# A change to a kernel

A Trainium2 kernel in Tile. Each change is traced through the code before it is run; then its result is given, and at the end why.

## The inputs

From the reference program:

~~~python
D_MODEL = 1024
BATCH = 1
SEQ = 512
DEPTH = 2
HEAD_DIM = 64
MIX_WIDTH = D_MODEL
N_HEADS_DIL = (MIX_WIDTH // 2) // HEAD_DIM
DIL_CONFIGS = ((128, 1), (512, 4), (2048, 16))
N_HEADS_MLA = (MIX_WIDTH // 2) // HEAD_DIM
MLA_NOPE = HEAD_DIM
MLA_ROPE = HEAD_DIM // 2
MLA_V = HEAD_DIM
Q_LORA = D_MODEL // 4
KV_LORA = D_MODEL // 8
D_FF = 4 * D_MODEL
ROPE_THETA = 10000.0
EPS = 1e-6
Q_BLOCK = 128
NEG_INF = -1e30
IN_SPLITS = (N_HEADS_DIL * HEAD_DIM, N_HEADS_DIL * HEAD_DIM, N_HEADS_DIL * HEAD_DIM, Q_LORA, KV_LORA, MLA_ROPE)
W_IN_COLS = sum(IN_SPLITS)
kernel_name = 'hybrid_dilated_mla_adaln_encoder'
_drawn_inputs = setup_inputs
def setup_inputs(seed: int = 0) -> dict:
    key = jax.random.key(seed)
    k = jax.random.split(key, 21)
    Ld = DEPTH
    f32 = jnp.float32
    def nrm(i, shape, fan_in, mult=1.0):
        return jax.random.normal(k[i], shape, f32) * (mult * fan_in ** -0.5)
    def gain(i, shape):
        return 1.0 + 0.02 * jax.random.normal(k[i], shape, f32)
    x = jax.random.normal(k[0], (BATCH, SEQ, D_MODEL), f32)
    c = jax.random.normal(k[1], (BATCH, D_MODEL), f32)
    offs = jax.random.randint(k[2], (BATCH, 1), 0, 1024, dtype=jnp.int32)
    positions = jnp.arange(SEQ, dtype=jnp.int32)[None, :] + offs
    return {
        'x': x,
        'c': c,
        'positions': positions,
        'w_mod': nrm(3, (Ld, D_MODEL, 6 * D_MODEL), D_MODEL, 0.5),
        'b_mod': 0.01 * jax.random.normal(k[4], (Ld, 6 * D_MODEL), f32),
        'g_norm_mix': gain(5, (Ld, D_MODEL)),
        'w_in': nrm(6, (Ld, D_MODEL, W_IN_COLS), D_MODEL),
        'g_q_dil': gain(7, (Ld, HEAD_DIM)),
        'g_k_dil': gain(8, (Ld, HEAD_DIM)),
        'g_cq': gain(9, (Ld, Q_LORA)),
        'w_q_up': nrm(10, (Ld, Q_LORA, N_HEADS_MLA * (MLA_NOPE + MLA_ROPE)), Q_LORA),
        'g_ckv': gain(11, (Ld, KV_LORA)),
        'w_kv_up': nrm(12, (Ld, KV_LORA, N_HEADS_MLA * (MLA_NOPE + MLA_V)), KV_LORA),
        'g_q_nope': gain(13, (Ld, MLA_NOPE)),
        'g_q_rope': gain(14, (Ld, MLA_ROPE)),
        'g_k_nope': gain(15, (Ld, MLA_NOPE)),
        'g_k_rope': gain(16, (Ld, MLA_ROPE)),
        'w_out': nrm(17, (Ld, MIX_WIDTH, D_MODEL), MIX_WIDTH),
        'g_norm_mlp': gain(18, (Ld, D_MODEL)),
        'w_mlp_in': nrm(19, (Ld, D_MODEL, D_FF), D_MODEL),
        'w_mlp_out': nrm(20, (Ld, D_FF, D_MODEL), D_FF),
    }
def setup_inputs(seed=0):
    import zlib
    import numpy as np
    out = dict(_drawn_inputs(seed))
    spreads = {}
    factors = {'g_norm_mix': 8.0,
     'g_q_dil': 8.0,
     'g_k_dil': 8.0,
     'g_cq': 8.0,
     'g_ckv': 8.0,
     'g_q_nope': 8.0,
     'g_q_rope': 8.0,
     'g_k_nope': 8.0,
     'g_k_rope': 8.0,
     'g_norm_mlp': 4.457}
    for name, (base, spread) in spreads.items():
        noise = np.random.default_rng([zlib.crc32(name.encode()), seed]).standard_normal(out[name].shape)
        drawn = base * np.exp(spread * noise) if base else spread * noise
        out[name] = jnp.asarray(drawn.astype(out[name].dtype))
    for name, factor in factors.items():
        out[name] = (out[name] * factor).astype(out[name].dtype)
    return out
~~~

## The kernel

This version passes the check below. Parts that the changes do not touch are left out, as marked.

~~~python
import math
from contextlib import ExitStack
import numpy as np
import concourse.bass as bass
import concourse.tile as tile
from concourse import mybir
from concourse._compat import with_exitstack
F32 = mybir.dt.float32
F32R = mybir.dt.float32r
I32 = mybir.dt.int32
AF = mybir.ActivationFunctionType
OP = mybir.AluOpType
AX = mybir.AxisListType
L = 2
D = 1024
S = 512
H = 8
EPS = 1e-6
NQ, NR = 64, 32
W_C = 416
CFGS = ((128, 1), (512, 4), (2048, 16))
SLOPES = [2.0 ** (-8.0 * (h + 1) / H) for h in range(H)]
C_BMOD, C_GMIX, C_GMLP, C_GQD, C_GKD, C_GCQ, C_GCKV, C_GQN, C_GKN, N_COL = 0, 48, 56, 64, 65, 66, 68, 69, 70, 71
@with_exitstack
def trunk(ctx: ExitStack, tc: tile.TileContext, a):
    nc = tc.nc
    V, A, G, T, SY = nc.vector, nc.scalar, nc.gpsimd, nc.tensor, nc.sync
    const = ctx.enter_context(tc.tile_pool(name="const", bufs=1))
    pool = ctx.enter_context(tc.tile_pool(name="pool", bufs=1))
    psum = ctx.enter_context(tc.tile_pool(name="psum", bufs=1, space=bass.MemoryType.PSUM))
    dram = ctx.enter_context(tc.tile_pool(name="dram", bufs=1, space=bass.MemoryType.DRAM))
    uid = [0]
# ... lines 33 to 43 stand in the diff
        return pool.tile([128, n], F32, tag="st", bufs=BUFS["st"], name=nm(name))
    def ps(tag, shape=(128, 512)):
        return psum.tile(list(shape), F32, tag=tag, bufs=BUFS[tag], name=nm(tag))
    def f(ap):
        return ap.bitcast(F32)
    def rot(i):
        return const.tile([128, 4, 2, 16], F32, tag=f"rot{i}", name=nm("rot"))
    def col(n, name):
        return const.tile([128, n], F32, name=nm(name))
    posc = const.tile([128, 4], I32, name="posc")
    SY.dma_start(posc, a["pos"].rearrange("(t p) -> p t", p=128))
    cs = col(8, "cs")
    SY.dma_start(cs, a["c"].rearrange("(p k) -> p k", k=8))
    inv = col(16, "inv")
    SY.dma_start(inv, bass.AP(tensor=a["inv"].tensor, offset=a["inv"].offset, ap=[[0, 128], [1, 16]]))
    pf = col(4, "pf")
    V.tensor_copy(pf, posc)
    ang = const.tile([128, 4, 16], F32, name="ang")
    for t in range(4):
        V.tensor_scalar(ang[:, t], inv, pf[:, t:t + 1], None, op0=OP.mult)
    kf = const.tile([128, 4, 16], F32, name="kf")
    V.tensor_scalar(kf, ang, 1.0 / (2 * math.pi), 12582912.0, op0=OP.mult, op1=OP.add)
    V.tensor_scalar(kf, kf, 12582912.0, None, op0=OP.subtract)
# ... lines 67 to 69 left out
    for cc in (c1, c2, c3):
        V.scalar_tensor_tensor(ang, kf, -cc, ang, op0=OP.mult, op1=OP.add)
# ... lines 72 to 74 left out
    V.tensor_scalar(kf, kf, -1.0, math.pi / 2, op0=OP.mult, op1=OP.add)
    sin = const.tile([128, 4, 16], F32, name="sin")
    cos = const.tile([128, 4, 16], F32, name="cos")
    A.activation(sin, ang, AF.Sin)
    A.activation(cos, kf, AF.Sin)
    pre = A.preload_act_table_set("natural_log_exp_and_others")
    tc.keep_in_program_order(pre)
    ctx.enter_context(tc.issue_after(pre.ins))
    e = small(8)
    A.activation(e, cs, AF.Exp, scale=-1.0)
    V.tensor_scalar(e, e, 1.0, None, op0=OP.add)
    V.reciprocal(e, e)
    V.tensor_tensor(cs, cs, e, op=OP.mult)
    csd = dram.tile([128, 8], F32, name="csd")
    SY.dma_start(csd, cs)
    cb = const.tile([128, D], F32, name="cb")
    csr = csd.rearrange("p k -> (p k)")
    SY.dma_start(cb, bass.AP(tensor=csr.tensor, offset=csr.offset, ap=[[0, 128], [1, D]]))
    modc = [col(48, f"mod{l}") for l in range(L)]
    cols = [col(N_COL, f"cols{l}") for l in range(L)]
# ... lines 95 to 101 stand in the diff
        V.tensor_tensor(modc[l][:, i0:i1], modc[l][:, i0:i1], cols[l][:, C_BMOD + i0:C_BMOD + i1], op=OP.add)
    amix = [col(8, f"am{l}") for l in range(L)]
    amlp = [col(8, f"al{l}") for l in range(L)]
    def mod_norm(l, second, early=False):
        b0 = 24 * second
        for i in range(16):
            mod_block(l, b0 + i, early)
        mod_done(l, b0, b0 + 16)
        dst = (amlp if second else amix)[l]
        g0 = C_GMLP if second else C_GMIX
        V.scalar_tensor_tensor(dst, modc[l][:, b0 + 8:b0 + 16], 1.0, cols[l][:, g0:g0 + 8],
                               op0=OP.add, op1=OP.mult)
    def mod_gate(l, second):
        b0 = 24 * second + 16
        for i in range(8):
            mod_block(l, b0 + i)
        mod_done(l, b0, b0 + 8)
    xT = [const.tile([128, S], F32, name=f"x{j}") for j in range(8)]
    for j in range(8):
        SY.dma_start(xT[j], a["xT"][j])
    ident = const.tile([128, 128], F32, name="ident")
    ones = const.tile([128, 128], F32, name="ones")
    SY.dma_start(ident, a["ident"])
    V.memset(ones, 1.0)
    mod_norm(0, 0, True)
    def rsqrt_tiny(v, n):
        y, t = small(n), small(n)
        A.activation(t, v, AF.Ln)
        A.activation(y, t, AF.Exp, scale=-0.5)
        V.tensor_tensor(t, v, y, op=OP.mult)
        V.scalar_tensor_tensor(t, t, -0.5, y, op0=OP.mult, op1=OP.mult)
        V.scalar_tensor_tensor(y, t, 1.5, y, op0=OP.add, op1=OP.mult)
        return y
    def load_split(src, n, shape=None, hi_eng=None, lo_eng=None):
        raw = pool.tile([128, 1024], F32, tag="raw", bufs=BUFS["raw"], name=nm("raw"))[:, :n]
        hi = pool.tile([128, 1024], F32R, tag="wh", bufs=BUFS["wh"], name=nm("wh"))[:, :n]
        lo = pool.tile([128, 1024], F32R, tag="wl", bufs=BUFS["wl"], name=nm("wl"))[:, :n]
        SY.dma_start(raw, src)
        A.activation(hi, raw, AF.Copy)
        (lo_eng or G).tensor_tensor(lo, raw, f(hi), op=OP.subtract)
        return hi, lo
    def mm3(out, sh, sl, mh, ml, first, last):
        T.matmul(out, sh, mh, start=first, stop=False)
        T.matmul(out, sl, mh, start=False, stop=False)
# ... lines 146 to 152 stand in the diff
            else:
                sq = s2([128, 256])
                A.activation(sq, xT[j][:, hf], AF.Square)
# ... lines 156 to 162 stand in the diff
        V.tensor_tensor(t, v, y, op=OP.mult)
# ... lines 164 to 170 stand in the diff
            V.scalar_tensor_tensor(lo, u, b_[:, j:j + 1], f(hi), op0=OP.add, op1=OP.subtract)
# ... lines 172 to 197 stand in the diff
            V.scalar_tensor_tensor(d, d, -1.0, d, op0=OP.mult, op1=OP.max)
            for h in range(8):
# ... lines 200 to 244 stand in the diff
    for l in range(L):
# ... lines 246 to 341 stand in the diff
            C = rot(2 * is_k)
            Sn = rot(2 * is_k + 1)
            ga = g[:, 0:16].rearrange("p (o d) -> p o d", o=1).to_broadcast([128, 4, 16])
            gb = g[:, 16:32].rearrange("p (o d) -> p o d", o=1).to_broadcast([128, 4, 16])
            V.tensor_tensor(C[:, :, 0], cos, ga, op=OP.mult)
            V.tensor_tensor(C[:, :, 1], cos, gb, op=OP.mult)
            V.tensor_tensor(Sn[:, :, 0], sin, gb, op=OP.mult)
# ... lines 349 to 462 stand in the diff
            V.scalar_tensor_tensor(xT[j][:, hf], p, gt[:, j:j + 1], xT[j][:, hf], op0=OP.mult, op1=OP.add)
        def out_tile(half, jj):
            hi, lo = load_split(a["wout"][l, half, jj], 1024)
            return (hi.rearrange("p (j k m) -> p j k m", j=2, k=4), lo.rearrange("p (j k m) -> p j k m", j=2, k=4))
        for jj in range(4):
            wh, wl = out_tile(0, jj)
            for j2 in range(2):
                p = ps("mm")
                for k in range(4):
                    mm3(p, wh[:, j2, k], wl[:, j2, k], OT[k][:, 0], OT[k][:, 1], k == 0, k == 3)
                add_x(2 * jj + j2, slice(0, S), p, gt1)
        mod_norm(l, 1)
        h2h, h2l = new_h()
        wo = [out_tile(1, jj) for jj in range(4)]
        for hf in HALF:
            for j in range(8):
                wh, wl = wo[j // 2]
                p = ps("mm")[:, :256]
                for k in range(4):
                    mm3(p, wh[:, j % 2, k], wl[:, j % 2, k], OT[4 + k][:, 0, hf], OT[4 + k][:, 1, hf], k == 0, k == 3)
                add_x(j, hf, p, gt1)
            norm(hf, amlp[l], modc[l][:, 24:32], h2h, h2l)
        mod_gate(l, 1)
        gt2 = modc[l][:, 40:48]
        if l + 1 < L:
            mod_norm(l + 1, 0)
# ... lines 489 to 495 stand in the diff
            V.tensor_tensor(r2[:, 1, hf], q, f(r2[:, 0, hf]), op=OP.subtract)
        def w1_tile(i):
            return tuple(t.rearrange("p (k m) -> p k m", k=8) for t in load_split(a["w1"][l, i], 1024))
        R2 = {}
        def mlp1(i, hf, w):
            n = hf.stop - hf.start
            p = ps("mm")[:, :n]
            for k in range(8):
                mm3(p, w[0][:, k], w[1][:, k], hx(h2h, k, hf.start, hf.stop), hx(h2l, k, hf.start, hf.stop), k == 0, k == 7)
            mlp1_post(p, hf, R2[i])
        FULL = slice(0, S)
# ... lines 507 to 513 stand in the diff
                    for i in range(4):
                        mlp1(i, hf, ws[i])
                rest = range(4, 8)
            else:
                rest = rng
            for i in rest:
                mlp1(i, FULL, w1_tile(i))
            if grp[1] - grp[0] == 8:
                for j in range(8):
                    w = tuple(t.rearrange("p (k m) -> p k m", k=8) for t in load_split(a["w2a"][l, grp[0] // 8, j], 1024))
                    p = ps("mm")
                    for k in range(8):
                        r2 = R2[grp[0] + k]
                        mm3(p, w[0][:, k], w[1][:, k], r2[:, 0], r2[:, 1], k == 0, k == 7)
                    add_x(j, FULL, p, gt2)
            else:
                gi = (grp[0] - 24) // 4
                ws = []
                for hf in ((FULL,) if gi == 0 else HALF):
                    n = hf.stop - hf.start
                    for j in range(8):
                        if j % 2 == 0 and len(ws) < 4:
                            ws.append(tuple(t.rearrange("p (j k m) -> p j k m", j=2, k=4)
                                            for t in load_split(a["w2b"][l, gi, j // 2], 1024)))
                        w = ws[j // 2]
                        p = ps("mm")[:, :n]
                        for k in range(4):
                            r2 = R2[grp[0] + k]
                            mm3(p, w[0][:, j % 2, k], w[1][:, j % 2, k], r2[:, 0, hf], r2[:, 1, hf], k == 0, k == 3)
                        add_x(j, hf, p, gt2)
                        if gi == 1 and l == L - 1:
                            SY.dma_start(a["out"][j][:, hf], xT[j][:, hf])
                    if gi == 1 and l + 1 < L:
                        norm(hf, amix[l + 1], modc[l + 1][:, 0:8], hh, hl)
def _layout(i):
    g = {k: np.ascontiguousarray(np.asarray(v)) for k, v in i.items()}
    ct = np.ascontiguousarray
    f32 = np.float32
    r = {}
    r["xT"] = ct(g["x"][0].T).reshape(8, 128, S)
    r["c"] = g["c"][0]
    r["pos"] = g["positions"][0]
    r["wmod"] = ct(g["w_mod"].transpose(0, 2, 1)).reshape(L, 48, 128, D)
    def cols(v):
        return v.reshape(L, -1, 128).transpose(0, 2, 1)
    def pad(v):
        return np.concatenate([v, np.zeros((L, 128 - v.shape[1]), f32)], 1)[:, :, None]
    def twice(v):
        return np.concatenate([v, v], 1)[:, :, None]
    r["cols"] = ct(np.concatenate([
# ... lines 564 to 573 stand in the diff
    w2 = g["w_mlp_out"]
    r["w2a"] = ct(w2[:, :3072].reshape(L, 3, 8, 128, 8, 128).transpose(0, 1, 4, 3, 2, 5)).reshape(L, 3, 8, 128, 1024)
    r["w2b"] = ct(w2[:, 3072:].reshape(L, 2, 4, 128, 4, 2, 128).transpose(0, 1, 4, 3, 5, 2, 6)).reshape(L, 2, 4, 128, 1024)
    r["ident"] = np.eye(128, dtype=f32)
    rel = np.abs(np.arange(S)[:, None] - np.arange(S)[None, :])
    n = sum(((rel % d == 0) & (rel // d <= wd // (2 * d))).astype(int) for wd, d in CFGS)
    r["lnc"] = np.where(n > 0, -np.log(np.maximum(n, 1)), 1e30).astype(f32).reshape(4, 128, S)
    r["inv"] = (np.float32(10000.0) ** (-np.arange(16, dtype=f32) / np.float32(16))).astype(f32)
    return r
def kernel(**inputs):
# ... lines 584 to 587 left out
    for name, v in _layout(inputs).items():
        arrays[f"in_{name}_dram"] = v
        aps[name] = nc.dram_tensor(f"in_{name}_dram", v.shape, mybir.dt.from_np(v.dtype), kind="ExternalInput").ap()
    aps["out"] = nc.dram_tensor("out_0_dram", (8, 128, S), F32, kind="ExternalOutput").ap()
# ... lines 592 to 594 left out
    return np.ascontiguousarray(r.results[0]["out_0_dram"].reshape(D, S).T)[None]
~~~

## The check

Each version is built for the chip and then run in the instruction-level simulator with its race detector on. The run must end, and the outputs must be finite and agree with the reference within bounds. A version can fail by a data race, a semaphore race, a deadlock, NaN or inf, wrong values, a read of memory that it has not written, or a refusal by the build. The simulator fills memory that was never written with NaN and refuses most reads of bytes that still belong to an earlier tile. Tile gives a tile its slot at its first write; tiles of one tag take their slots in the order in which the code first writes them, while other ready work may be reordered; a deadlock over slots is found when the kernel is built.

## Change 1, to the kernel above

~~~diff
--- before.py
+++ after.py
@@ -33,11 +33,9 @@
     def nm(p):
         uid[0] += 1
         return f"{p}{uid[0]}"
-    BUFS = dict(h=8, raw=2, wm=1, wh=4, wl=4, z=20, s=3, P=3, b=2, o=1, n=4, u=2, mm=4, sc=2, tr=2, st=12)
-    def z(shape, dt=F32, name="z"):
-        return pool.tile(shape, dt, tag="z", bufs=BUFS["z"], name=nm(name))
-    def ht(shape, dt=F32R, name="h"):
-        return pool.tile(shape, dt, tag="h", bufs=BUFS["h"], name=nm(name))
+    BUFS = dict(h=8, qk=8, ot=8, pt=4, zz=3, raw=2, wh=4, wl=4, P=3, b=2, s=2, o=1, st=12, mm=4, sc=2, tr=2)
+    def t4(tag, shape, dt=F32R):
+        return pool.tile(list(shape), dt, tag=tag, bufs=BUFS[tag], name=nm(tag))
     def s2(shape=(128, 512), dt=F32, tag="s"):
         return pool.tile(list(shape), dt, tag=tag, bufs=BUFS[tag], name=nm(tag))
     def small(n, name="t"):
@@ -95,7 +93,7 @@
     for l in range(L):
         SY.dma_start(cols[l], a["cols"][l])
     def mod_block(l, i, early=False):
-        w = z([128, D], F32, "wm") if early else s2([128, D], tag="wm")
+        w = t4(("qk", "ot")[i % 2] if early else "zz", [128, D], F32)
         SY.dma_start(w, a["wmod"][l, i])
         V.scalar_tensor_tensor(w, w, 1.0, cb, op0=OP.mult, op1=OP.mult, accum_out=modc[l][:, i:i + 1])
     def mod_done(l, i0, i1):
@@ -146,7 +144,8 @@
         T.matmul(out, sh, ml, start=False, stop=last)
     HALF = [slice(0, 256), slice(256, 512)]
     def norm(hf, A_, b_, hh, hl):
-        acc = s2([128, 256], tag="n")
+        w1_, w2_ = s2([128, 2, 256], tag="P"), s2([128, 2, 256], tag="P")
+        acc, v, y, t = w1_[:, 0], w1_[:, 1], w2_[:, 0], w2_[:, 1]
         for j in range(8):
             if j == 0:
                 A.activation(acc, xT[j][:, hf], AF.Square)
@@ -156,7 +155,6 @@
                 V.tensor_tensor(acc, acc, sq, op=OP.add)
         p = ps("mm")[:, :256]
         T.matmul(p, ones, acc, start=True, stop=True)
-        v, y, t = (s2([128, 256], tag="n") for _ in range(3))
         V.tensor_scalar(v, p, 1.0 / D, EPS, op0=OP.mult, op1=OP.add)
         A.activation(t, v, AF.Ln)
         A.activation(y, t, AF.Exp, scale=-0.5)
@@ -164,7 +162,7 @@
         V.scalar_tensor_tensor(t, t, -0.5, y, op0=OP.mult, op1=OP.mult)
         V.scalar_tensor_tensor(y, t, 1.5, y, op0=OP.add, op1=OP.mult)
         for j in range(8):
-            u = s2([128, 256], tag="u")
+            u = s2([128, 256], tag="b")
             V.scalar_tensor_tensor(u, xT[j][:, hf], A_[:, j:j + 1], y, op0=OP.mult, op1=OP.mult)
             hi, lo = hh[j // 2][:, j % 2, hf], hl[j // 2][:, j % 2, hf]
             A.activation(hi, u, AF.Identity, bias=b_[:, j:j + 1])
@@ -172,26 +170,26 @@
     def new_h():
         hh, hl = [], []
         for i in range(4):
-            hh.append(ht([128, 2, S]))
-            hl.append(ht([128, 2, S]))
+            hh.append(t4("h", [128, 2, S]))
+            hl.append(t4("h", [128, 2, S]))
         return hh, hl
     bias_d = dram.tile([4, 8, 128, S], F32, name="bias")
     def make_bias():
-        posr = z([128, S], I32)
+        posr = t4("ot", [128, S], I32)
         SY.dma_start(posr, bass.AP(tensor=a["pos"].tensor, offset=a["pos"].offset, ap=[[0, 128], [1, S]]))
         hl16 = []
         for src, n in ((posr, S), (posc, 4)):
-            it = z([128, 2, n], I32)
-            ft = z([128, 2, n])
+            it = t4("ot", [128, 2, n], I32)
+            ft = t4("ot", [128, 2, n], F32)
             V.tensor_scalar(it[:, 0], src, 16, None, op0=OP.arith_shift_right)
             V.tensor_scalar(it[:, 1], src, 65535, None, op0=OP.bitwise_and)
             V.tensor_copy(ft, it)
             hl16.append((ft[:, 0], ft[:, 1]))
         (rh, rl), (ch, cl) = hl16
         for qb in range(4):
-            ln = z([128, S])
+            ln = t4("ot", [128, S], F32)
             SY.dma_start(ln, a["lnc"][qb])
-            d, d2 = z([128, S]), z([128, S])
+            d, d2 = t4("ot", [128, S], F32), t4("ot", [128, S], F32)
             V.tensor_scalar(d, rh, ch[:, qb:qb + 1], None, op0=OP.subtract)
             V.tensor_scalar(d2, rl, cl[:, qb:qb + 1], None, op0=OP.subtract)
             V.scalar_tensor_tensor(d, d, 65536.0, d2, op0=OP.mult, op1=OP.add)
@@ -200,45 +198,39 @@
                 b = s2()
                 V.scalar_tensor_tensor(b, d, SLOPES[h], ln, op0=OP.mult, op1=OP.add)
                 SY.dma_start(bias_d[qb, h], b)
-    def softmax_pt(h, qb, score_fn, bias, pt):
-        sc = ps("sc")
-        score_fn(sc, qb)
-        m, l_, r_ = small(1), small(1), small(1)
-        P = s2(tag="P")
-        if bias:
-            b = s2(tag="b")
-            SY.dma_start(b, bias_d[qb, h])
-            V.tensor_tensor_reduce(P, sc, b, op0=OP.add, op1=OP.min, scale=1.0, scalar=3e38, accum_out=m)
-            A.activation(P, P, AF.Exp, bias=m, scale=-1.0, accum_out=l_)
-        else:
-            V.tensor_reduce(m, sc, axis=AX.X, op=OP.max, negate=True)
-            A.activation(P, sc, AF.Exp, bias=m, scale=1.0, accum_out=l_)
-        V.reciprocal(r_, l_)
-        G.tensor_scalar(P, P, r_, 0.0, op0=OP.mult, op1=OP.add)
-        tr = ps("tr", (128, 4, 128))
-        for kc in range(4):
-            T.transpose(tr[:, kc], P[:, kc * 128:(kc + 1) * 128], ident)
-        for i in range(2):
-            hi, lo = pt[i][0][:, :, qb * 128:(qb + 1) * 128], pt[i][1][:, :, qb * 128:(qb + 1) * 128]
-            src = tr[:, 2 * i:2 * i + 2]
-            A.activation(hi, src, AF.Copy)
-            V.tensor_tensor(lo, src, f(hi), op=OP.subtract)
-    def head(h, score_fn, bias, vfn, o):
-        pt = [(ht([128, 2, S]), ht([128, 2, S])) for _ in range(2)]
+    def head(h, hd, score, bias, vals, o):
+        pt = [(t4("pt", [128, 4, 256]), t4("pt", [128, 4, 256])) for _ in range(2)]
         for qb in range(4):
-            softmax_pt(h, qb, score_fn, bias, pt)
+            sc = ps("sc")
+            score(hd, sc, qb)
+            m, l_, r_ = small(1), small(1), small(1)
+            P = s2(tag="P")
+            if bias:
+                b = s2(tag="b")
+                SY.dma_start(b, bias_d[qb, h])
+                V.tensor_tensor_reduce(P, sc, b, op0=OP.add, op1=OP.min, scale=1.0, scalar=3e38, accum_out=m)
+                A.activation(P, P, AF.Exp, bias=m, scale=-1.0, accum_out=l_)
+            else:
+                V.tensor_reduce(m, sc, axis=AX.X, op=OP.max, negate=True)
+                A.activation(P, sc, AF.Exp, bias=m, scale=1.0, accum_out=l_)
+            V.reciprocal(r_, l_)
+            G.tensor_scalar(P, P, r_, 0.0, op0=OP.mult, op1=OP.add)
+            tr = ps("tr", (128, 4, 128))
+            for kc in range(4):
+                T.transpose(tr[:, kc], P[:, kc * 128:(kc + 1) * 128], ident)
+            c0 = (qb % 2) * 128
+            hi, lo = (t[:, :, c0:c0 + 128] for t in pt[qb // 2])
+            A.activation(hi, tr, AF.Copy)
+            V.tensor_tensor(lo, tr, f(hi), op=OP.subtract)
         po = ps("mm")
-        for kc in range(4):
-            for w in range(2):
-                T.matmul(po, vfn(kc), pt[kc // 2][w][:, kc % 2], start=(kc == 0 and w == 0), stop=(kc == 3 and w == 1))
+        for qh in range(2):
+            for kc in range(4):
+                for w in range(2):
+                    T.matmul(po[:, HALF[qh]], vals(hd, kc), pt[qh][w][:, kc], start=(kc == 0 and w == 0), stop=(kc == 3 and w == 1))
         lo = s2()
-        r = slice(64 * (h % 2), 64 * (h % 2) + 64)
+        r = slice(64 * hd, 64 * hd + 64)
         A.activation(lo[0:64], po[64:128], AF.Copy)
         V.tensor_tensor(o[r], po[0:64], lo[0:64], op=OP.add)
-    def o_split(o, ot):
-        A.activation(ot[:, 0], o, AF.Copy)
-        G.tensor_tensor(ot[:, 1], o, f(ot[:, 0]), op=OP.subtract)
-    late = []
     hh, hl = new_h()
     for hf in HALF:
         norm(hf, amix[0], modc[0][:, 0:8], hh, hl)
@@ -246,96 +238,66 @@
         cl = cols[l]
         def hx(t, k, c0, c1):
             return t[k // 2][:, k % 2, c0:c1]
-        kcol = col(1, "kcol")
+        OT = []
+        sm = (NQ + NR) ** -0.5
+        kcol, mcol = col(1, "kcol"), col(1, "mcol")
         V.tensor_tensor(kcol, cl[:, C_GQD:C_GQD + 1], cl[:, C_GKD:C_GKD + 1], op=OP.mult)
         V.tensor_scalar(kcol, kcol, -(64.0 ** -0.5), None, op0=OP.mult)
-        def group(src, n, halves):
-            ws = {}
-            def w(k):
-                i = k // 2
-                if i not in ws:
-                    hi, lo = load_split(src[i], 2 * n)
-                    ws[i] = (hi.rearrange("p (k n) -> p k n", k=2), lo.rearrange("p (k n) -> p k n", k=2))
-                return ws[i][0][:, k % 2], ws[i][1][:, k % 2]
-            banks = {}
-            for tbs in (((0, 1), (2, 3)) if halves else ((0, 1, 2, 3),)):
-                for tb in tbs:
-                    banks[tb] = ps("mm")[:, :n]
+        V.memset(mcol, sm)
+        V.tensor_tensor(mcol[:64], cl[:64, C_GQN:C_GQN + 1], cl[:64, C_GKN:C_GKN + 1], op=OP.mult)
+        V.tensor_scalar(mcol[:64], mcol[:64], sm, None, op0=OP.mult)
+        def group(src, n):
+            ws = []
+            for i in range(4):
+                hi, lo = load_split(src[i], 2 * n)
+                ws.append((hi.rearrange("p (k n) -> p k n", k=2), lo.rearrange("p (k n) -> p k n", k=2)))
+            for half in range(2):
+                banks = [ps("mm")[:, :n] for _ in range(2)]
                 for k in range(8):
-                    wh, wl = w(k)
-                    for tb in tbs:
-                        mm3(banks[tb], hx(hh, k, tb * 128, tb * 128 + 128), hx(hl, k, tb * 128, tb * 128 + 128),
-                            wh, wl, k == 0, k == 7)
-                for tb in tbs:
-                    yield tb, banks[tb]
-        QS = [z([128, 2, S], F32R, "qs") for _ in range(4)]
-        KH = [z([128, 2, S], F32R, "kh") for _ in range(4)]
-        KL = [z([128, 2, S], F32R, "kl") for _ in range(4)]
-        def qk_post(gi, dup, half):
-            for pr in range(4):
-                tr = ps("tr", (128, 2, 2, 128))
-                for hd in range(2):
                     for t in range(2):
-                        src = dup[t][:, 2 * pr + hd].rearrange("p a b -> p (a b)")
-                        T.transpose(tr[:, hd, t], src, ident)
-                src = tr.rearrange("p h t c -> p h (t c)")
-                if gi == 0:
-                    q = QS[pr][:, :, HALF[half]]
-                    A.activation(q, src, AF.Copy)
-                    V.tensor_tensor(q[64:128], src[64:128], f(q[64:128]), op=OP.subtract)
-                else:
-                    kh, kl = KH[pr][:, :, HALF[half]], KL[pr][:, :, HALF[half]]
-                    A.activation(kh, src, AF.Copy, scale=kcol)
-                    V.scalar_tensor_tensor(kl, src, kcol, f(kh), op0=OP.mult, op1=OP.subtract)
-        for gi in range(2):
-            dup = []
-            for tb, bank in group(a["win"][l, gi], 512, gi == 0):
-                sq = s2()
-                A.activation(sq, bank, AF.Square)
+                        c0 = half * 256 + t * 128
+                        mm3(banks[t], hx(hh, k, c0, c0 + 128), hx(hl, k, c0, c0 + 128),
+                            ws[k // 2][0][:, k % 2], ws[k // 2][1][:, k % 2], k == 0, k == 7)
+                yield half, banks
+        def dil_prep(pr):
+            QS, KH, KL = (t4("qk", [128, 2, S]) for _ in range(3))
+            VD = t4("qk", [128, 4, 2, 2, 64])
+            for half, banks in group(a["win"][l, pr], 384):
                 v = small(8)
-                V.tensor_reduce(v, sq.rearrange("p (h d) -> p h d", h=8), axis=AX.X, op=OP.add)
+                for t in range(2):
+                    sq = s2([128, 4, 64])
+                    A.activation(sq.rearrange("p h d -> p (h d)"), banks[t][:, 0:256], AF.Square)
+                    V.tensor_reduce(v[:, 4 * t:4 * t + 4], sq, axis=AX.X, op=OP.add)
                 V.tensor_scalar(v, v, 1.0 / 64, EPS, op0=OP.mult, op1=OP.add)
                 rs = rsqrt_tiny(v, 8)
-                dq = z([128, 8, 2, 64], F32, "dq")
-                V.tensor_tensor(dq, bank.rearrange("p (h o d) -> p h o d", h=8, o=1).to_broadcast([128, 8, 2, 64]),
-                                rs.rearrange("p (h o d) -> p h o d", o=1, d=1).to_broadcast([128, 8, 2, 64]), op=OP.mult)
-                dup.append(dq)
-                if len(dup) == 2:
-                    qk_post(gi, dup, tb // 2)
-                    dup = []
-        if l == 0:
-            make_bias()
-        VD = []
-        for tb, bank in group(a["win"][l, 2], 512, False):
-            vt = z([128, 8, 2, 64], F32R, "vd")
-            src = bank.rearrange("p (h d) -> p h d", h=8)
-            A.activation(vt[:, :, 0], src, AF.Copy)
-            V.tensor_tensor(vt[:, :, 1], src, f(vt[:, :, 0]), op=OP.subtract)
-            VD.append(vt)
-        kr = const.tile([128, 4, NR], F32, tag="kr", name=nm("kr"))
-        cn = [z([128, 2, 384], F32, "cn") for _ in range(2)]
-        for tb, bank in group(a["winc"][l], W_C, False):
-            sq = s2()
-            v = small(3)
-            for i, (c0, c1_) in enumerate(((0, 256), (256, 384), (384, 416))):
-                A.activation(sq[:, c0:c1_], bank[:, c0:c1_], AF.Square, scale=(c1_ - c0) ** -0.5, accum_out=v[:, i:i + 1])
-            V.tensor_scalar(v, v, EPS, None, op0=OP.add)
-            rs = rsqrt_tiny(v, 3)
-            c_ = cn[tb // 2][:, tb % 2]
-            V.tensor_scalar(c_[:, 0:256], bank[:, 0:256], rs[:, 0:1], None, op0=OP.mult)
-            V.tensor_scalar(c_[:, 256:384], bank[:, 256:384], rs[:, 1:2], None, op0=OP.mult)
-            V.tensor_scalar(kr[:, tb], bank[:, 384:416], rs[:, 2:3], None, op0=OP.mult)
-        CT = []
-        for i in range(3):
-            tr = ps("tr", (128, 4, 128))
-            for tb in range(4):
-                T.transpose(tr[:, tb], cn[tb // 2][:, tb % 2, i * 128:(i + 1) * 128], ident)
-            ct = z([128, 2, S], F32R, "ct")
-            src = tr.rearrange("p t c -> p (t c)")
-            g = cl[:, C_GCQ + i:C_GCQ + i + 1]
-            A.activation(ct[:, 0], src, AF.Copy, scale=g)
-            V.scalar_tensor_tensor(ct[:, 1], src, g, f(ct[:, 0]), op0=OP.mult, op1=OP.subtract)
-            CT.append(ct)
+                dq = t4("zz", [128, 2, 4, 2, 64], F32)
+                for t in range(2):
+                    V.tensor_tensor(dq[:, t], banks[t][:, 0:256].rearrange("p (h o d) -> p h o d", h=4, o=1).to_broadcast([128, 4, 2, 64]),
+                                    rs[:, 4 * t:4 * t + 4].rearrange("p (h o d) -> p h o d", o=1, d=1).to_broadcast([128, 4, 2, 64]),
+                                    op=OP.mult)
+                    src = banks[t][:, 256:384].rearrange("p (h d) -> p h d", h=2)
+                    vt = VD[:, 2 * half + t]
+                    A.activation(vt[:, :, 0], src, AF.Copy)
+                    V.tensor_tensor(vt[:, :, 1], src, f(vt[:, :, 0]), op=OP.subtract)
+                for is_k in range(2):
+                    tr = ps("tr", (128, 2, 2, 128))
+                    for hd in range(2):
+                        for t in range(2):
+                            T.transpose(tr[:, hd, t], dq[:, t, 2 * is_k + hd].rearrange("p a b -> p (a b)"), ident)
+                    src = tr.rearrange("p h t c -> p h (t c)")
+                    if is_k:
+                        kh, kl = KH[:, :, HALF[half]], KL[:, :, HALF[half]]
+                        A.activation(kh, src, AF.Copy, scale=kcol)
+                        V.scalar_tensor_tensor(kl, src, kcol, f(kh), op0=OP.mult, op1=OP.subtract)
+                    else:
+                        q = QS[:, :, HALF[half]]
+                        A.activation(q, src, AF.Copy)
+                        V.tensor_tensor(q[64:128], src[64:128], f(q[64:128]), op=OP.subtract)
+            def score(hd, sc, qb):
+                q = QS[:, hd, qb * 128:(qb + 1) * 128]
+                T.matmul(sc, q, KH[:, hd], start=True, stop=False)
+                T.matmul(sc, q, KL[:, hd], start=False, stop=True)
+            return score, lambda hd, kc: VD[:, kc, hd].rearrange("p a b -> p (a b)")
         def rope_tables(src, is_k):
             g = col(NR, "gr")
             SY.dma_start(g, bass.AP(tensor=src.tensor, offset=src.offset, ap=[[0, 128], [1, NR]]))
@@ -349,114 +311,129 @@
             V.tensor_scalar(Sn[:, :, 0], Sn[:, :, 0], -1.0, None, op0=OP.mult)
             V.tensor_tensor(Sn[:, :, 1], sin, ga, op=OP.mult)
             return C, Sn
-        Cq, Sq = rope_tables(a["gqr"][l], 0)
-        Ck, Sk = rope_tables(a["gkr"][l], 1)
-        sm = (NQ + NR) ** -0.5
-        mcol = col(1, "mcol")
-        V.memset(mcol, sm)
-        V.tensor_tensor(mcol[:64], cl[:64, C_GQN:C_GQN + 1], cl[:64, C_GKN:C_GKN + 1], op=OP.mult)
-        V.tensor_scalar(mcol[:64], mcol[:64], sm, None, op0=OP.mult)
-        krot = rot(4)
-        kv_ = kr.rearrange("p t (a d) -> p t a d", a=2)
-        t1 = s2([128, 4, 2, 16])
-        G.tensor_tensor(krot, kv_, Ck, op=OP.mult)
-        G.tensor_tensor(t1[:, :, 0], kv_[:, :, 1], Sk[:, :, 0], op=OP.mult)
-        G.tensor_tensor(t1[:, :, 1], kv_[:, :, 0], Sk[:, :, 1], op=OP.mult)
-        G.tensor_tensor(krot, krot, t1, op=OP.add)
-        OT = []
-        def pair_loop(score_of, bias, v_of, heads):
-            o = None
-            for h in heads:
-                if h % 2 == 0:
-                    o = s2(tag="o")
-                head(h, score_of(h), bias, v_of(h), o)
-                if h % 2:
-                    ot = z([128, 2, S], F32R, "ot")
-                    o_split(o, ot)
-                    OT.append(ot)
-        def dil_score(h):
-            def fn(sc, qb):
-                q = QS[h // 2][:, h % 2, qb * 128:(qb + 1) * 128]
-                T.matmul(sc, q, KH[h // 2][:, h % 2], start=True, stop=False)
-                T.matmul(sc, q, KL[h // 2][:, h % 2], start=False, stop=True)
-            return fn
-        pair_loop(dil_score, True, lambda h: lambda kc: VD[kc][:, h].rearrange("p a b -> p (a b)"), range(8))
-        wkv = load_split(a["wkv"][l], 1024)
-        for g in range(2):
-            wq = load_split(a["wq"][l, g], 768)
-            wqh, wql = (t.rearrange("p (k n) -> p k n", k=2) for t in wq)
-            QH, QL, MH, ML = ([z([128, 2, S], F32R, "mq") for _ in range(2)] for _ in range(4))
-            VM = [z([128, 2, 4, 2, 64], F32R, "vm") for _ in range(2)]
+        def latent():
+            kr = const.tile([128, 4, NR], F32, tag="kr", name=nm("kr"))
+            cn = [t4("ot", [128, 2, 384], F32) for _ in range(2)]
+            for half, banks in group(a["winc"][l], W_C):
+                sq = s2()
+                v = small(6)
+                for t in range(2):
+                    for i, (c0, c1_) in enumerate(((0, 256), (256, 384), (384, 416))):
+                        A.activation(sq[:, c0:c1_], banks[t][:, c0:c1_], AF.Square, scale=(c1_ - c0) ** -0.5,
+                                     accum_out=v[:, 3 * t + i:3 * t + i + 1])
+                V.tensor_scalar(v, v, EPS, None, op0=OP.add)
+                rs = rsqrt_tiny(v, 6)
+                for t in range(2):
+                    r_ = rs[:, 3 * t:3 * t + 3]
+                    V.tensor_scalar(cn[half][:, t, 0:256], banks[t][:, 0:256], r_[:, 0:1], None, op0=OP.mult)
+                    V.tensor_scalar(cn[half][:, t, 256:384], banks[t][:, 256:384], r_[:, 1:2], None, op0=OP.mult)
+                    V.tensor_scalar(kr[:, 2 * half + t], banks[t][:, 384:416], r_[:, 2:3], None, op0=OP.mult)
+            CT = []
+            for i in range(3):
+                tr = ps("tr", (128, 4, 128))
+                for tb in range(4):
+                    T.transpose(tr[:, tb], cn[tb // 2][:, tb % 2, i * 128:(i + 1) * 128], ident)
+                ct = t4("ot", [128, 2, S])
+                src = tr.rearrange("p t c -> p (t c)")
+                g = cl[:, C_GCQ + i:C_GCQ + i + 1]
+                A.activation(ct[:, 0], src, AF.Copy, scale=g)
+                V.scalar_tensor_tensor(ct[:, 1], src, g, f(ct[:, 0]), op0=OP.mult, op1=OP.subtract)
+                CT.append(ct)
+            Cq, Sq = rope_tables(a["gqr"][l], 0)
+            Ck, Sk = rope_tables(a["gkr"][l], 1)
+            krot = rot(4)
+            kv_ = kr.rearrange("p t (a d) -> p t a d", a=2)
+            t1 = s2([128, 4, 2, 16])
+            G.tensor_tensor(krot, kv_, Ck, op=OP.mult)
+            G.tensor_tensor(t1[:, :, 0], kv_[:, :, 1], Sk[:, :, 0], op=OP.mult)
+            G.tensor_tensor(t1[:, :, 1], kv_[:, :, 0], Sk[:, :, 1], op=OP.mult)
+            G.tensor_tensor(krot, krot, t1, op=OP.add)
+            return CT, Cq, Sq, krot
+        def mla_prep(pr, lat):
+            CT, Cq, Sq, krot = lat
+            wh, wl = load_split(a["wup"][l, pr], 640)
+            QH, QL, MH, ML = (t4("qk" if pr == 2 else "h", [128, 2, S]) for _ in range(4))
+            VM = t4("qk", [128, 4, 2, 2, 64])
             for half in range(2):
-                q96, k96 = z([128, 2, 4, 96]), z([128, 2, 4, 96])
+                v = small(12)
+                banks = []
                 for t in range(2):
                     tb = 2 * half + t
                     tk = slice(tb * 128, tb * 128 + 128)
-                    pq = ps("mm")[:, :384]
+                    bk = ps("mm")[:, :448]
+                    banks.append(bk)
+                    mm3(bk[:, 0:256], CT[2][:, 0, tk], CT[2][:, 1, tk], wh[:, 384:640], wl[:, 384:640], True, True)
                     for k in range(2):
-                        mm3(pq, CT[k][:, 0, tk], CT[k][:, 1, tk], wqh[:, k], wql[:, k], k == 0, k == 1)
-                    pk = ps("mm")
-                    mm3(pk, CT[2][:, 0, tk], CT[2][:, 1, tk], wkv[0][:, g * 512:(g + 1) * 512],
-                        wkv[1][:, g * 512:(g + 1) * 512], True, True)
-                    qv = pq.rearrange("p (h d) -> p h d", h=4)
-                    kv = pk.rearrange("p (h d) -> p h d", h=4)
-                    vh, vl = VM[half][:, t, :, 0], VM[half][:, t, :, 1]
-                    A.activation(vh, kv[:, :, 64:128], AF.Copy)
-                    V.tensor_tensor(vl, kv[:, :, 64:128], f(vh), op=OP.subtract)
-                    sq = s2()
-                    A.activation(sq[:, :384], pq, AF.Square)
-                    v = small(12)
-                    s_ = sq[:, :384].rearrange("p (h d) -> p h d", h=4)
-                    V.tensor_reduce(v[:, 0:4], s_[:, :, 0:64], axis=AX.X, op=OP.add)
-                    V.tensor_reduce(v[:, 8:12], s_[:, :, 64:96], axis=AX.X, op=OP.add)
-                    sk = s2()
-                    sk_ = sk[:, :256].rearrange("p (h d) -> p h d", h=4)
-                    A.activation(sk_, kv[:, :, 0:64], AF.Square)
-                    V.tensor_reduce(v[:, 4:8], sk_, axis=AX.X, op=OP.add)
-                    V.tensor_scalar(v[:, 0:8], v[:, 0:8], 1.0 / NQ, EPS, op0=OP.mult, op1=OP.add)
-                    V.tensor_scalar(v[:, 8:12], v[:, 8:12], 1.0 / NR, EPS, op0=OP.mult, op1=OP.add)
-                    rs = rsqrt_tiny(v, 12)
-                    def rb(c0, n):
-                        return rs[:, c0:c0 + 4].rearrange("p (h o) -> p h o", o=1).to_broadcast([128, 4, n])
-                    q9, k9 = q96[:, t], k96[:, t]
-                    V.tensor_tensor(q9[:, :, 0:64], qv[:, :, 0:64], rb(0, 64), op=OP.mult)
-                    V.tensor_tensor(k9[:, :, 0:64], kv[:, :, 0:64], rb(4, 64), op=OP.mult)
-                    xr = s2([128, 2, 4, 32])
-                    V.tensor_tensor(xr[:, 0], qv[:, :, 64:96], rb(8, 32), op=OP.mult)
+                        mm3(bk[:, 256:448], CT[k][:, 0, tk], CT[k][:, 1, tk], wh[:, k * 192:(k + 1) * 192],
+                            wl[:, k * 192:(k + 1) * 192], k == 0, k == 1)
+                    sq = s2([128, 320])
+                    A.activation(sq, bk[:, 128:448], AF.Square)
+                    V.tensor_reduce(v[:, 4 * t:4 * t + 4], sq[:, 0:256].rearrange("p (h d) -> p h d", h=4), axis=AX.X, op=OP.add)
+                    V.tensor_reduce(v[:, 8 + 2 * t:10 + 2 * t], sq[:, 256:320].rearrange("p (h d) -> p h d", h=2), axis=AX.X, op=OP.add)
+                V.tensor_scalar(v[:, 0:8], v[:, 0:8], 1.0 / NQ, EPS, op0=OP.mult, op1=OP.add)
+                V.tensor_scalar(v[:, 8:12], v[:, 8:12], 1.0 / NR, EPS, op0=OP.mult, op1=OP.add)
+                rs = rsqrt_tiny(v, 12)
+                n96 = t4("zz", [128, 2, 4, 96], F32)
+                for t in range(2):
+                    tb = 2 * half + t
+                    bk = banks[t]
+                    src = bk[:, 0:128].rearrange("p (h d) -> p h d", h=2)
+                    vt = VM[:, tb]
+                    A.activation(vt[:, :, 0], src, AF.Copy)
+                    V.tensor_tensor(vt[:, :, 1], src, f(vt[:, :, 0]), op=OP.subtract)
+                    n9 = n96[:, t]
+                    V.tensor_tensor(n9[:, :, 0:64], bk[:, 128:384].rearrange("p (h d) -> p h d", h=4),
+                                    rs[:, 4 * t:4 * t + 4].rearrange("p (h o) -> p h o", o=1).to_broadcast([128, 4, 64]), op=OP.mult)
+                    xr = s2([128, 2, 2, 32])
+                    V.tensor_tensor(xr[:, 0], bk[:, 384:448].rearrange("p (h d) -> p h d", h=2),
+                                    rs[:, 8 + 2 * t:10 + 2 * t].rearrange("p (h o) -> p h o", o=1).to_broadcast([128, 2, 32]), op=OP.mult)
                     x0 = xr[:, 0].rearrange("p h (a d) -> p h a d", a=2)
                     x1 = xr[:, 1].rearrange("p h (a d) -> p h a d", a=2)
                     def tb4(t_):
-                        return t_.rearrange("p (o d) -> p o d", o=1).to_broadcast([128, 4, 16])
+                        return t_.rearrange("p (o d) -> p o d", o=1).to_broadcast([128, 2, 16])
                     for i in range(2):
                         G.tensor_tensor(x1[:, :, i], x0[:, :, 1 - i], tb4(Sq[:, tb, i]), op=OP.mult)
                     for i in range(2):
                         G.tensor_tensor(x0[:, :, i], x0[:, :, i], tb4(Cq[:, tb, i]), op=OP.mult)
-                    G.tensor_tensor(q9[:, :, 64:96], xr[:, 0], xr[:, 1], op=OP.add)
-                    G.tensor_copy(k9[:, :, 64:96], krot[:, tb].rearrange("p (o a) d -> p o (a d)", o=1).to_broadcast([128, 4, 32]))
-                for pr in range(2):
-                    for src9, is_k in ((q96, False), (k96, True)):
-                        tr = ps("tr", (128, 2, 2, 128))
-                        for hd in range(2):
-                            for t in range(2):
-                                T.transpose(tr[:96, hd, t], src9[:, t, 2 * pr + hd], ident)
-                        src = tr.rearrange("p h t c -> p h (t c)")[:96]
-                        dh, dl = ((MH, ML) if is_k else (QH, QL))
-                        dh, dl = dh[pr][:96, :, HALF[half]], dl[pr][:96, :, HALF[half]]
-                        if is_k:
-                            A.activation(dh, src, AF.Copy, scale=mcol[:96])
-                            V.scalar_tensor_tensor(dl, src, mcol[:96], f(dh), op0=OP.mult, op1=OP.subtract)
-                        else:
-                            A.activation(dh, src, AF.Copy)
-                            V.tensor_tensor(dl, src, f(dh), op=OP.subtract)
-            def mla_score(h):
-                def fn(sc, qb):
-                    i, j = (h % 4) // 2, h % 2
-                    qs = slice(qb * 128, (qb + 1) * 128)
-                    mm3(sc, QH[i][:96, j, qs], QL[i][:96, j, qs], MH[i][:96, j], ML[i][:96, j], True, True)
-                return fn
-            pair_loop(mla_score, False,
-                      lambda h: lambda kc: VM[kc // 2][:, kc % 2, h % 4].rearrange("p a b -> p (a b)"),
-                      range(4 * g, 4 * g + 4))
+                    G.tensor_tensor(n9[:, 2:4, 64:96], xr[:, 0], xr[:, 1], op=OP.add)
+                    G.tensor_copy(n9[:, 0:2, 64:96], krot[:, tb].rearrange("p (o a) d -> p o (a d)", o=1).to_broadcast([128, 2, 32]))
+                for is_k in range(2):
+                    tr = ps("tr", (128, 2, 2, 128))
+                    for hd in range(2):
+                        for t in range(2):
+                            T.transpose(tr[:96, hd, t], n96[:, t, (0 if is_k else 2) + hd], ident)
+                    src = tr.rearrange("p h t c -> p h (t c)")[:96]
+                    dh, dl = (MH, ML) if is_k else (QH, QL)
+                    dh, dl = dh[:96, :, HALF[half]], dl[:96, :, HALF[half]]
+                    if is_k:
+                        A.activation(dh, src, AF.Copy, scale=mcol[:96])
+                        V.scalar_tensor_tensor(dl, src, mcol[:96], f(dh), op0=OP.mult, op1=OP.subtract)
+                    else:
+                        A.activation(dh, src, AF.Copy)
+                        V.tensor_tensor(dl, src, f(dh), op=OP.subtract)
+            def score(hd, sc, qb):
+                qs = slice(qb * 128, (qb + 1) * 128)
+                mm3(sc, QH[:96, hd, qs], QL[:96, hd, qs], MH[:96, hd], ML[:96, hd], True, True)
+            return score, lambda hd, kc: VM[:, kc, hd].rearrange("p a b -> p (a b)")
+        def heads(pr, bias, prepared):
+            score, vals = prepared
+            o = s2(tag="o")
+            for hd in range(2):
+                head(2 * pr + hd, hd, score, bias, vals, o)
+            ot = t4("ot", [128, 2, S])
+            A.activation(ot[:, 0], o, AF.Copy)
+            G.tensor_tensor(ot[:, 1], o, f(ot[:, 0]), op=OP.subtract)
+            OT.append(ot)
+        p = dil_prep(0)
+        if l == 0:
+            make_bias()
+        heads(0, True, p)
+        heads(1, True, dil_prep(1))
+        lat = latent()
+        heads(2, True, dil_prep(2))
+        heads(3, True, dil_prep(3))
+        for pr in range(4):
+            heads(pr, False, mla_prep(pr, lat))
         mod_gate(l, 0)
         gt1 = modc[l][:, 16:24]
         def add_x(j, hf, p, gt):
@@ -489,7 +466,7 @@
             hh, hl = new_h()
         def mlp1_post(p, hf, r2):
             n = hf.stop - hf.start
-            r, q = s2([128, n]), s2([128, n])
+            r, q = s2([128, n], tag="P"), s2([128, n])
             A.activation(r, p, AF.Relu)
             V.tensor_tensor(q, r, r, op=OP.mult)
             A.activation(r2[:, 0, hf], r, AF.Square)
@@ -507,7 +484,7 @@
         for grp in ((0, 8), (8, 16), (16, 24), (24, 28), (28, 32)):
             rng = range(*grp)
             for i in rng:
-                R2[i] = z([128, 2, S], F32R, "r2")
+                R2[i] = t4(("qk", "ot")[i % 2], [128, 2, S])
             if grp[0] == 0:
                 ws = [w1_tile(i) for i in range(4)]
                 for hf in HALF:
@@ -564,10 +541,13 @@
         cols(g["b_mod"]), cols(g["g_norm_mix"]), cols(g["g_norm_mlp"]), twice(g["g_q_dil"]), twice(g["g_k_dil"]),
         cols(g["g_cq"]), cols(g["g_ckv"]), pad(g["g_q_nope"]), pad(g["g_k_nope"])], 2))
     w = g["w_in"].reshape(L, 4, 2, 128, -1)
-    r["win"] = ct(w[..., :1536].reshape(L, 4, 2, 128, 3, 512).transpose(0, 4, 1, 3, 2, 5)).reshape(L, 3, 4, 128, 1024)
+    r["win"] = ct(w[..., :1536].reshape(L, 4, 2, 128, 3, 4, 128).transpose(0, 5, 1, 3, 2, 4, 6)).reshape(L, 4, 4, 128, 768)
     r["winc"] = ct(w[..., 1536:].transpose(0, 1, 3, 2, 4)).reshape(L, 4, 128, 2 * W_C)
-    r["wq"] = ct(g["w_q_up"].reshape(L, 2, 128, 2, 384).transpose(0, 3, 2, 1, 4)).reshape(L, 2, 128, 768)
-    r["wkv"] = g["w_kv_up"]
+    q = g["w_q_up"].reshape(L, 2, 128, 4, 2, 96)
+    q = np.concatenate([q[..., :64].reshape(L, 2, 128, 4, 128), q[..., 64:].reshape(L, 2, 128, 4, 64)], -1)
+    kv = g["w_kv_up"].reshape(L, 128, 4, 2, 128)
+    kv = np.concatenate([kv[..., 64:].reshape(L, 128, 4, 128), kv[..., :64].reshape(L, 128, 4, 128)], -1)
+    r["wup"] = ct(np.concatenate([q.transpose(0, 3, 2, 1, 4).reshape(L, 4, 128, 384), kv.transpose(0, 2, 1, 3)], -1))
     r["gqr"], r["gkr"] = g["g_q_rope"], g["g_k_rope"]
     r["wout"] = ct(g["w_out"].reshape(L, 2, 4, 128, 4, 2, 128).transpose(0, 1, 4, 3, 5, 2, 6)).reshape(L, 2, 4, 128, 1024)
     r["w1"] = ct(g["w_mlp_in"].reshape(L, 8, 128, 32, 128).transpose(0, 3, 2, 1, 4)).reshape(L, 32, 128, 1024)
~~~

### Trace

1. The hunks, in order.
 - BUFS: `z` (20), `wm`, `n` and `u` go; `qk=8`, `ot=8`, `pt=4`, `zz=3` come; `s` falls from 3 to 2; `t4` replaces `z` and `ht`.
 - `mod_block`: early weights in `qk`/`ot`, later ones in `zz`.
 - `norm`: acc, v, y, t become halves of two `P` tiles; `u` moves to `b`.
 - `make_bias`: all tiles in `ot`. `head`: softmax inlined, `pt` tiles [128,4,256], `po` filled in two column halves.
 - `dil_prep`, `latent`, `mla_prep`, `heads`: work per pair of heads; CT, cn and OT in `ot`; Q/K/V in `qk` or `h`.
 - MLP: `r` in `P`, R2 in `qk`/`ot`. Layout: `win` regrouped by pair, `wup` replaces `wq` and `wkv`.

2. Space. Before, in KiB: h 32, raw 8, wm 4, wh 16, wl 16, z 80, s 6, P 6, b 4, o 2, n 4, u 2, which is 180. After: h 32, qk 32, ot 32, pt 16, zz 12, raw 8, wh 16, wl 16, P 6, b 4, s 4, o 2, also 180. The largest `st` tile is still `small(12)`. PSUM stays 4+2+2 = 8 banks. No growth.

3. Layouts. `win` becomes (L, pair, 4, 128, 2·3·128 = 768), which matches `load_split(src[i], 2 * n)` with n = 384. `wup` has 2·192 + 256 = 640 columns: q for k at `k * 192`, then values and k-nope at 384:640. In `bk`, values are 0:128, k-nope 128:256, q-nope 256:384, rope 384:448. The slices in `mla_prep` agree, and `n96` heads 0–1 are k, 2–3 are q, as in `(0 if is_k else 2) + hd`.

4. Is it harmful that one bank takes two accumulation groups (`bk[:, 0:256]` then `bk[:, 256:448]`, and the halves of `po`)? The second start clears the written-bits of the whole bank, per the Trainium skill's PSUM page, but the first group is already finished and its data stays. Matmuls start and complete in program order, so the groups do not interleave. Closed.

5. `norm`: `w1_` and `w2_` take 2 of 3 `P` slots; `acc` is written at j = 0 before it is read, `v` before `A.activation(t, v, AF.Ln)`. In `head`, `hi` and `lo` cover columns c0 to c0+128 of `pt[qb // 2]`, so all 256 columns are written before `po` reads them. Closed.

6. `qk`, layer 0. The early blocks use and free 8 slots. Each `dil_prep` holds 4 (VD, QS, KH, KL). `VM` adds one per MLA pair, and pair 2 adds four more. Even all together, VM0–VM3 plus pair 2's four is 8. `h`: hh and hl hold 8 until `dil_prep(3)`; pairs 0 and 1 take 8, pair 3 takes pair 0's after its heads. Nothing blocks in code order.

7. `ot`, by first writes. `make_bias` holds at most ft, ft4, ln, d, d2 = 5, and frees them. Then OT0 and OT1. `latent` adds 2 cn and 3 CT: 7 at most, and cn is freed after the transposes, leaving OT0, OT1, CT0–2 = 5. OT2, OT3: 7. `heads(0, False, …)` writes OT4: 8. `heads(1, False, …)` writes OT5, which needs a ninth slot.

8. Can any of the eight be free by then? OT0–OT4 are read by the output projection, whose code comes after all heads. CT0–2 are read by every `mla_prep(pr, lat)`, including pairs 2 and 3, later in the code. In code order no slot is free. Since ready work may be reordered, the question is whether pairs 2 and 3 can be prepared ahead of the OT5 write.

9. `mla_prep(2)` can: its operands are in `qk`, and it needs no `o`. Its `s`, `mm`, `st`, `tr` and `zz` tiles turn over.

10. `mla_prep(3)` follows `heads(2)` in code, so its tiles of `s` and `mm` come after those of `heads(2)` in their tags. Tag `o` has one slot. The `o` of pair 1 is read by `A.activation(ot[:, 0], o, AF.Copy)` and by the G subtract, both of which write OT5, so it stays held. The `o` of pair 2 is first written by `V.tensor_tensor(o[r], po[0:64], lo[0:64], op=OP.add)`, which therefore cannot run.

11. Heads hd = 0 and hd = 1 of pair 2 otherwise proceed up to that line: their `pt` tiles are freed by the `po` matmuls. Each leaves one `po` (tag `mm`) and one `lo` (tag `s`) waiting for `o`. So `mm` has 2 of 4 slots held, and `s` has 2 of 2.

12. `mla_prep(3)`, half 0: two banks fill from CT, and now `mm` is 4 of 4. `sq = s2([128, 320])` needs a third `s` slot and cannot be written. Without it `v`, `rs` and the reads that free the two banks do not occur. Half 1 then has no `mm` slot, so its `mm3(bk[:, 0:256], CT[2][:, 0, tk], …)` and the CT[0], CT[1] reads for token blocks 2 and 3 never run. All three CT tiles stay unreleased.

13. Could the output projection release OT0–OT3 instead? The first half reads only `OT[k]` for k < 4, but its `p = ps("mm")` comes after the `mm` tiles of `mla_prep(3)` and of pair 3's heads, which are stuck. That way out closes.

14. The circle: OT5 waits for a CT slot; CT waits for half 1 of `mla_prep(3)`; that waits for `mm` and `s`; those wait for pair 2's `o`; that waits for pair 1's `o`, which waits for OT5.

15. Remaining places. R2 goes over `qk` and `ot`, 8+8 slots once OT is dead; each group of 8 takes four in each tag. `zz` for `mod_gate` turns over after each block. Among the new operand forms are SBUF or PSUM reads by A and V; G touches SBUF only (among others `P`, `xr`, `n9`, `o`). No race or unwritten read shows.

16. Weighing: the only fault found is the slot circle of step 14, in layer 0. It rests on counts and the in-tag order, so no schedule escapes it, and it is met at the build before any value is computed. The forecast is a deadlock.

Verdict before the run: it deadlocks (chance of passing: 7 in 100).

### Result

The version deadlocked.

~~~text
DeadlockException: Deadlock detected!
Tile rot1777_8119 (needed by I-8121, InstTensorTensor from kernel.py::308) is waiting for a slot of tag 'rot0' of pool 'const' (bufs=1); all of that tag's slots are held by rot370_1487.
Tile rot1778_8120 (needed by I-8123, InstTensorTensor from kernel.py::310) is waiting for a slot of tag 'rot1' of pool 'const' (bufs=1); all of that tag's slots are held by rot371_1488.
Tile ot776_3060 (needed by I-3061, InstActivation from kernel.py::424) is waiting for a slot of tag 'ot' of pool 'pool' (bufs=8); all of that tag's slots are held by ot229_875, ot335_1287, ot364_1466, ot366_1474, ot368_1482, ot482_1918, ot588_2330, ot682_2695.
Tile wh989_3921 (needed by I-3924, InstActivation from kernel.py::138) is waiting for a slot of tag 'wh' of pool 'pool' (bufs=4); all of that tag's slots are held by wh872_3429, wh974_3819, wh979_3853, wh984_3887.
Tile raw1020_4018 (needed by I-4021, InstDMACopy from kernel.py::137) is waiting for a slot of tag 'raw' of pool 'pool' (bufs=2); all of that tag's slots are held by raw1017_4012, raw988_3920.
Tile o809_3224 (needed by I-3324, InstTensorTensor from kernel.py::233) is waiting for a slot of tag 'o' of pool 'pool' (bufs=1); all of that tag's slots are held by o715_2859.
Tile s881_3450 (needed by I-3451, InstActivation from kernel.py::370) is waiting for a slot of tag 's' of pool 'pool' (bufs=2); all of that tag's slots are held by s839_3322, s869_3422.
Tile mm892_3515 (needed by I-3516, InstMatmult from kernel.py::142) is waiting for a slot of tag 'mm' of pool 'psum' (bufs=4); all of that tag's slots are held by mm838_3305, mm868_3405, mm880_3440, mm882_3454.
If the tiles on a line above must be live at the same time, raise bufs= for their tag or give some of them another tag.
  line 572, in kernel: with tile.TileContext(nc) as tc:
~~~

## Trying a fix

Step 14 found it. `ot776` is OT5; the eight `ot` holders are CT (`ot364`, `ot366`, `ot368`) and OT0–OT4. `o809`, `s881` and `mm892` are its waits on `o`, `s` and `mm`. Code order needs ten slots at OT6; moving CT to `qk` needs no extra space.

~~~diff
--- before.py
+++ after.py
@@ -334,5 +334,5 @@
                 for tb in range(4):
                     T.transpose(tr[:, tb], cn[tb // 2][:, tb % 2, i * 128:(i + 1) * 128], ident)
-                ct = t4("ot", [128, 2, S])
+                ct = t4("qk", [128, 2, S])
                 src = tr.rearrange("p t c -> p (t c)")
                 g = cl[:, C_GCQ + i:C_GCQ + i + 1]
~~~

`ot` now peaks at OT0–OT7, eight. In code order `qk` holds CT plus four in `dil_prep(2)` and `dil_prep(3)`, seven, and CT plus five in `mla_prep(2)`, eight. Since first writes in a tag keep code order, the earliest unfinished instruction can always get its slot. Tile sizes and totals stay the same. `qk` has no spare slot at its peak, and values of the regrouped layouts have not yet run; both look sound. Chance of passing: 88 in 100.

The patched version passed the check.

The patched version passed, which bears out that taking CT out of `ot` cures the fault; it was not run on a chip. The layouts, bank groups and R2 tiles are now also checked in the simulator. It gives up overlap: CT, pair 2's four and pair 3's four would be eleven `qk` tiles, so `dil_prep(3)` cannot be fully prepared while pair 2's are held. Ten slots for `ot` would also satisfy the count, at 8 KiB more per partition, but they do not fit: `pool` would hold more than 188 KiB, `xT` and `cb` take 20, and `ident` and `ones` take 1, which passes the roughly 208 KiB that the Trainium skill's SBUF page gives as usable.

## Why change 1 failed

The check's text gives the rule: a tile takes its slot at its first write, in code order within its tag, and, as the message shows, an unreleased tile keeps it. So each tag's live tiles must fit at every first write unless other ready work can release one. Before the change the OT and CT tiles came from `z`, with 20 slots, so these lines did not meet that limit.

On a chip. The build stops while the instructions are being ordered, so no program exists and nothing reaches a chip.

The trace in hindsight. Steps 7, 8 and 10 to 14 decided it, and the message bears them out. Step 13's way out stays closed, in agreement with the `wh` and `raw` waits. One small slip stands in step 1: it puts all tiles of `make_bias` in `ot`, but `b = s2()` there stays in `s`; nothing rests on it. The judgements in steps 4 and 15 about banks and R2 were not tested by the failing run, since the build stopped; the patched version keeps those lines and passed the check in the simulator.

To carry over. When a change moves tiles into a smaller shared tag, count the live tiles at each first write in code order, including outputs kept for a late consumer and inputs still needed by later iterations. If one is over, follow whether run-ahead work can release a slot through the other tags.
